# A change to a kernel

A Trainium2 kernel in Tile for eight cores. Each change is traced through the code before it is run; then its result is given, and at the end why.

## The inputs

From the reference program:

~~~python
D_MODEL = 1024
BATCH = 1
SEQ = 1024
DEPTH = 1
CONV_WIDTH = D_MODEL // 2
CONV_K = 3
N_HEADS = 4
HEAD_DIM = D_MODEL // 16
V_DIM = 2 * HEAD_DIM
ATTN_WIDTH = N_HEADS * V_DIM
N_BRANCH = 2
D_FF = 4 * D_MODEL
Q_BLOCK = 128
EPS = 1e-6
IN_WIDTH = 3 * CONV_WIDTH + 3 * ATTN_WIDTH + N_BRANCH * D_MODEL
kernel_name = "hybrid_shortconv_diffattn_alibi_encoder"
_drawn_inputs = setup_float32
def setup_float32(seed: int = 0) -> dict:
    key = jax.random.key(0)
    ks = jax.random.split(key, 12)
    f32 = jnp.float32
    n = lambda k, shp: jax.random.normal(k, shp, dtype=f32)
    return {
        "x": n(ks[0], (BATCH, SEQ, D_MODEL)),
        "w_in": n(ks[1], (DEPTH, D_MODEL, IN_WIDTH)) * D_MODEL ** -0.5,
        "b_gate": 0.01 * n(ks[2], (DEPTH, N_BRANCH, D_MODEL)),
        "conv_w": n(ks[3], (DEPTH, CONV_K, CONV_WIDTH)) * CONV_K ** -0.5,
        "w_conv_out": n(ks[4], (DEPTH, CONV_WIDTH, D_MODEL)) * CONV_WIDTH ** -0.5,
        "lambda_qk": 0.1 * n(ks[5], (DEPTH, 4, HEAD_DIM)),
        "subln_g": 1.0 + 0.02 * n(ks[6], (DEPTH, V_DIM)),
        "w_attn_out": n(ks[7], (DEPTH, ATTN_WIDTH, D_MODEL)) * ATTN_WIDTH ** -0.5,
        "w_o": n(ks[8], (DEPTH, D_MODEL, D_MODEL)) * D_MODEL ** -0.5,
        "norm_g": 1.0 + 0.02 * n(ks[9], (DEPTH, 4, D_MODEL)),
        "w_ff1": n(ks[10], (DEPTH, D_MODEL, D_FF)) * D_MODEL ** -0.5,
        "w_ff2": n(ks[11], (DEPTH, D_FF, D_MODEL)) * D_FF ** -0.5,
    }
def setup_float32(seed=0):
    import zlib
    import numpy as np
    out = dict(_drawn_inputs(seed))
    spreads = {}
    factors = {'b_gate': 8.0, 'subln_g': 5.575}
    for name, (base, spread) in spreads.items():
        noise = np.random.default_rng([zlib.crc32(name.encode()), seed]).standard_normal(out[name].shape)
        drawn = base * np.exp(spread * noise) if base else spread * noise
        out[name] = __import__('jax').numpy.asarray(drawn.astype(out[name].dtype))
    for name, factor in factors.items():
        out[name] = (out[name] * factor).astype(out[name].dtype)
    return out
def setup_inputs():
    return {k: jnp.asarray(v).astype(jnp.bfloat16) for k, v in setup_float32(0).items()}
~~~

## The kernel

This version passes the check below. Lines that stand in the diff are not repeated here, as marked.

~~~python
import numpy as np
# ... lines 2 to 12 stand in the diff
def input_shard_spec():
    return {}
def _tables():
    bf = ml_dtypes.bfloat16
    ident = np.eye(128, dtype=np.float32).astype(bf)
    qaug = np.zeros((33, 1024), np.float32)
    kaug = np.zeros((NH, 33, 1024), np.float32)
    kaug[:, 32, :] = 1.0
    dd = np.zeros((NH, 128, 128), np.float32)
    a = np.arange(128, dtype=np.float32)
    for r in range(8):
        sl = slice(r * 128, (r + 1) * 128)
        qaug[3 * r, sl] = 1.0
        qaug[3 * r + 1, sl] = 1.0
        qaug[3 * r + 2, sl] = a
    for h in range(NH):
        s = 2.0 ** (-8.0 * (h + 1) / NH)
        dd[h] = -s * np.abs(a[:, None] - a[None, :])
        for r in range(8):
            for kb in range(8):
                if r == kb:
                    continue
                sg = 1.0 if r > kb else -1.0
                sl = slice(kb * 128, (kb + 1) * 128)
                kaug[h, 3 * r, sl] = sg * s * a
                kaug[h, 3 * r + 1, sl] = sg * s * 128.0 * (kb - r)
                kaug[h, 3 * r + 2, sl] = -sg * s
    return ident, qaug.astype(bf), kaug.astype(bf), dd.astype(bf)
def kernel(tc, ins, outs):
    nc = tc.nc
    x, out = ins["x"][0], outs[0][0]
    w_in, b_gate, conv_w = ins["w_in"][0], ins["b_gate"][0], ins["conv_w"][0]
    w_co, lqk, subg = ins["w_conv_out"][0], ins["lambda_qk"][0], ins["subln_g"]
    w_ao, w_o, ng = ins["w_attn_out"][0], ins["w_o"][0], ins["norm_g"][0]
    w1, w2 = ins["w_ff1"][0], ins["w_ff2"][0]
    ident_np, qaug_np, kaug_np, dd_np = _tables()
# ... lines 49 to 61 stand in the diff
        pmm = st.enter_context(tc.psum_pool(name="pmm", bufs=5))
        ptr = st.enter_context(tc.psum_pool(name="ptr", bufs=3))
        def mmt(name="mm"):
            return pmm.tile([128, 512], F32, name=name, tag="mm")
        def trt(name="tr"):
# ... lines 67 to 132 stand in the diff
        w1t = [wts.tile([128, 8, 512], BF, name=f"w1_{c}", tag=f"w1_{c}") for c in range(8)]
        wcov = w_co.rearrange("(r t q) c -> t r q c", t=4, q=16)
        waov = w_ao.rearrange("(t p) c -> p t c", p=128)
# ... lines 136 to 168 stand in the diff
            t = wk.tile([128, n], F32, name=name + "t", tag="rst")
            G.tensor_scalar(t[:], ssq, scale, EPS, ALU.mult, ALU.add)
# ... lines 171 to 184 stand in the diff
            ssq = wk.tile([128, 1], F32, name="ssq", tag="ssq", bufs=4)
            S.activation(sqj[:], xt, AF.Square, accum_out=ssq[:])
            return rstd_of(ssq[:], 1, "rx")
        def x_scale(i, r):
            xt = xr[i // 4][:, i % 4, :]
            V.tensor_scalar(xt, xt, r[:], None, ALU.mult)
        def x_tr(i):
            xt = xr[i // 4][:, i % 4, :]
# ... lines 193 to 289 stand in the diff
            for kh in range(2):
                p = mmt("s1")
                inb = (qb // 4 == kh)
                mm = T.matmul(p[:], qT[0:88, qb * 128:(qb + 1) * 128], kT[0:88, kh * 512:(kh + 1) * 512],
                              start=True, stop=not inb)
                if inb:
                    c = (qb % 4) * 128
                    mm = T.matmul(p[:, c:c + 128], ident[:], ddt[:], start=False, stop=True)
                V.reduce_max(mx[:, qb, kh:kh + 1], p[:], axis=AX.X)
            return mm
        def mrow(hf):
            sl = slice(hf * 4, hf * 4 + 4)
            V.tensor_reduce(mneg[:, sl], mx[:, sl, :], AX.X, ALU.max, negate=True)
            p = mmt("mr")
            for t in range(4):
                qb = hf * 4 + t
# ... lines 306 to 315 stand in the diff
                mm = T.matmul(p[:], kT[0:97, kb * 128:(kb + 1) * 128], qT[0:97, hf * 512:(hf + 1) * 512],
                              start=True, stop=not inb)
                if inb:
                    c = (kb % 4) * 128
                    mm = T.matmul(p[:, c:c + 128], ident[:], ddt[:], start=False, stop=True)
                S.activation(pT[hf][:, kb, :], p[:], AF.Exp)
            return mm
        osend = act.tile([128, 8, 128], BF, name="osend")
        def pv(qb):
            hf, t = divmod(qb, 4)
            po = act_t("po")
            for kb in range(8):
                mm = T.matmul(po[:, 0:130], pT[hf][:, kb, t * 128:(t + 1) * 128], vt[:, kb, :],
                              start=(kb == 0), stop=(kb == 7))
            rl = wk.tile([128, 1], F32, name="rl", tag="rl")
            V.reciprocal(rl[:], po[:, 128:129])
            V.tensor_scalar(osend[:, qb, :], po[:, 0:128], rl[:], None, ALU.mult)
            return mm
# ... lines 334 to 407 stand in the diff
        V.tensor_tensor(lp[:], lqb[:, 0::2, :], lqb[:, 1::2, :], ALU.mult)
        ls = cst.tile([128, 2], F32, name="ls")
        V.reduce_sum(ls[:], lp[:], axis=AX.X)
        le = cst.tile([128, 2], F32, name="le")
        S.activation(le[:], ls[:], AF.Exp)
        neglam = cst.tile([128, 1], F32, name="neglam")
        V.scalar_tensor_tensor(neglam[:], le[:, 1:2], -0.2, le[:, 0:1], ALU.add, ALU.subtract)
        g12 = act.tile([128, 1024], BF, name="g12", tag="t6")
        xg2 = act.tile([128, 1024], BF, name="xg2", tag="t7")
        G.tensor_scalar(gb[0][:], gb[0][:], 0.5, None, ALU.mult)
        G.tensor_tensor(g12[:], gb[0][:], gb[1][:], ALU.mult)
        G.tensor_tensor(xg2[:], xo[:], gb[1][:], ALU.mult)
        ccm.__exit__(None, None, None)
        ovw = orv[:].rearrange("p (h j) f -> p h j f", j=2)
        oc = act.tile([128, 4, 128], BF, name="oc")
        V.scalar_tensor_tensor(oc[:], ovw[:, :, 1, :], neglam[:], ovw[:, :, 0, :], ALU.mult, ALU.add)
        osq = act.tile([128, 4, 128], BF, name="osq")
        V.tensor_tensor(osq[:], oc[:], oc[:], ALU.mult)
# ... lines 426 to 444 stand in the diff
        for h in range(4):
            T.transpose(pt[:, h * 128:(h + 1) * 128], oc[:, h, :], ident[:])
        oT = act.tile([128, 4, 128], BF, name="oT")
        V.tensor_scalar(oT[:].rearrange("p a b -> p (a b)"), pt[:, 0:512], sgs[:], None, ALU.mult)
        mg1 = act.tile([128, 8, 128], BF, name="mg1", tag="t1")
        mg = act.tile([128, 8, 128], BF, name="mg", tag="t2")
        for hh in range(2):
            p = mmt("ya")
            for c4 in range(4):
                c = hh * 4 + c4
                for t in range(4):
                    T.matmul(p[:, c4 * 128:(c4 + 1) * 128], wao[:, t, c * 128:(c + 1) * 128], oT[:, t, :],
                             start=(t == 0), stop=(t == 3))
            sl = slice(hh * 4, (hh + 1) * 4)
            V.scalar_tensor_tensor(mg1[:, sl, :], gr[1][:, sl, :], 1.0,
                                   p[:].rearrange("p (c f) -> p c f", c=4), ALU.add, ALU.mult)
            V.tensor_tensor(mg[:, sl, :], mg0[:, sl, :], mg1[:, sl, :], ALU.add)
        cols = [(0, 512), (512, 384), (896, 128)]
        mp = [act_t("mp0"), act_t("mp1"), mmt("mp2")]
        for t in range(4):
            for n in (0, 1):
                a, w = cols[n]
                T.matmul(mp[n][:, 0:w], mg[:, t, :], wo[:, t, a:a + w], start=(t == 0), stop=False)
        for n in range(3):
            a, w = cols[n]
            for t in range(4 if n < 2 else 0, 8):
                T.matmul(mp[n][:, 0:w], mg[:, t, :], wo[:, t, a:a + w], start=(t == 0), stop=(t == 7))
        ms = act.tile([128, 3], F32, name="ms")
        for n in range(3):
            S.activation(sqj[:, 0:cols[n][1]], mp[n][:, 0:cols[n][1]], AF.Square, scale=0.5,
                         accum_out=ms[:, n:n + 1])
# ... lines 476 to 482 stand in the diff
        for n in range(3):
            a, w = cols[n]
            V.scalar_tensor_tensor(h2[:, a:a + w], mp[n][:, 0:w], mr[:], g12[:, a:a + w], ALU.mult, ALU.mult)
            V.tensor_tensor(h2[:, a:a + w], h2[:, a:a + w], xg2[:, a:a + w], ALU.add)
            for c in range(a // 128, (a + w) // 128):
                T.transpose(pt[:, c * 128:(c + 1) * 128], h2[:, c * 128:(c + 1) * 128], ident[:])
# ... lines 489 to 503 stand in the diff
            p = mmt("f1")
            for f in range(4):
                for kt in range(8):
                    T.matmul(p[:, f * 128:(f + 1) * 128], w1t[c][:, kt, f * 128:(f + 1) * 128], hT[:, kt, :],
                             start=(kt == 0), stop=(kt == 7))
            rl_ = wk.tile([128, 512], BF, name="relu", tag="relu")
            S.activation(rl_[:], p[:], AF.Relu)
# ... lines 511 to 542 stand in the diff
~~~

## The check

Each version is built for the chip and then run in the instruction-level simulator with its race detector on. The run must end, and the outputs must be finite and agree with the reference within bounds. A version can fail by a data race, a semaphore race, a deadlock, NaN or inf, wrong values, a read of memory that it has not written, or a refusal by the build. The simulator fills memory that was never written with NaN and refuses most reads of bytes that still belong to an earlier tile. Tile gives a tile its slot at its first write; tiles of one tag take their slots in the order in which the code first writes them, while other ready work may be reordered; a deadlock over slots is found when the kernel is built. The race detector takes semaphore waits and drains, with what follows from them, as order. Queue order serves between TensorE's matmuls and transposes, except in the row-tile case below; on another engine it does not order a compute instruction's write after an earlier compute instruction's read, whatever the distance. It also counts as data races, when nothing orders them, two engines on one PSUM bank and 32-partition quadrant, reads included; two matmuls from different row tiles of one tiling mode into one bank and quadrant; and two Pool instructions in which different Q7 cores both read or both write the same 16 partitions, the cores being counted from each operand's start partition. A wait on an engine's compute instruction covers its earlier compute instructions. Most reads of SBUF or PSUM bytes last written under another tensor's name are refused, padding included.

## Change 1, to the kernel above

~~~diff
--- before.py
+++ after.py
@@ -2,11 +2,17 @@
 import ml_dtypes
 import concourse.bass as bass
 from concourse import mybir
+from concourse.replica_groups import (
+    CoreAddress,
+    get_dma_mask_from_physical,
+    logical_to_physical_core_id,
+)
 BF = mybir.dt.bfloat16
 F32 = mybir.dt.float32
 AF = mybir.ActivationFunctionType
 ALU = mybir.AluOpType
 AX = mybir.AxisListType
+DEPTH = 3
 GROUPS = [list(range(8))]
 NH = 4
 EPS = 1e-6
@@ -49,13 +55,15 @@
     ident_d = nc.inline_tensor(ident_np, name="identtab")
     qaug_d = nc.inline_tensor(qaug_np, name="qaugtab")
     kaug_d = nc.inline_tensor(kaug_np.reshape(NH * 33, 1024), name="kaugtab")
+    q_ = np.arange(128)
+    pair_d = nc.inline_tensor((q_[:, None] % 64 == q_[None, :] % 64).astype(np.float32), name="pairtab")
     dd_d = nc.inline_tensor(dd_np.reshape(NH * 128, 128), name="ddtab")
     V, S, G, T, Y = nc.vector, nc.scalar, nc.gpsimd, nc.tensor, nc.sync
     ET = mybir.EngineType
     from contextlib import ExitStack
     with ExitStack() as st:
         cst = st.enter_context(tc.sbuf_pool(name="cst", bufs=1))
-        big = st.enter_context(tc.sbuf_pool(name="big", bufs=6))
+        big = st.enter_context(tc.sbuf_pool(name="big", bufs=1))
         wts = st.enter_context(tc.sbuf_pool(name="wts", bufs=1))
         act = st.enter_context(tc.sbuf_pool(name="act", bufs=1))
         wk = st.enter_context(tc.sbuf_pool(name="wk", bufs=2))
@@ -67,66 +75,64 @@
             return ptr.tile([128, 1024], BF, name=name, tag="tr")
         def act_t(name="ac"):
             return ptr.tile([128, 512], F32, name=name, tag="tr")
-        vall = big.tile([128, 8, 512], BF, name="vall", tag="big")
         zr = act.tile([128, 4, 128], BF, name="zr")
         gr = [act.tile([128, 8, 128], BF, name=f"gr{n}") for n in range(2)]
         orv = act.tile([128, 8, 128], BF, name="orv")
         ccm = tc.collective(
-            replica_groups=GROUPS, shared_outs=[vall[:], zr[:], gr[0][:], gr[1][:], orv[:]], sems=5)
+            replica_groups=GROUPS, shared_outs=[zr[:], gr[0][:], gr[1][:], orv[:]], sems=4)
         cc = ccm.__enter__()
         st.enter_context(tc.manual_schedule(engines={ET.PE, ET.SP, ET.Activation, ET.DVE}))
-        xr = [big.tile([128, 4, 1024], BF, name=f"xr{hf}", tag="big") for hf in range(2)]
+        xr = [big.tile([128, 4, 1024], BF, name=f"xr{hf}", tag=f"b{hf}") for hf in range(2)]
         def load_x(i):
             Y.dma_start(out=xr[i // 4][:, i % 4, :], in_=x[i * 128:(i + 1) * 128, :])
-        load_x(0)
-        load_x(1)
         pid = Y.partition_id()
         head = pid // 2
-        win = wts.tile([128, 8, 640], BF, name="win", tag="win")
+        win = wts.tile([128, 8, 704], BF, name="win", tag="win")
         w_in_v = w_in.rearrange("(t p) c -> p t c", p=128)
-        bases = [1536, 2048, 512, 2560, 0, 1024]
-        def load_w(gi):
-            Y.dma_start(out=win[:, :, gi * 64:(gi + 1) * 64],
-                        in_=w_in_v[:, :, bass.ds(pid * 64 + bases[gi], 64)])
+        bases = {0: 1536, 64: 2048, 256: 512, 320: 0, 384: 1024}
+        def load_w(c0):
+            Y.dma_start(out=win[:, :, c0:c0 + 64], in_=w_in_v[:, :, bass.ds(pid * 64 + bases[c0], 64)])
         def load_wg(n):
-            Y.dma_start(out=win[:, :, 384 + n * 128:512 + n * 128],
+            Y.dma_start(out=win[:, :, 448 + n * 128:576 + n * 128],
                         in_=w_in_v[:, :, bass.ds(pid * 128 + 3072 + n * 1024, 128)])
         g0 = cst.tile([128, 8], BF, name="g0")
+        ident = cst.tile([128, 128], BF, name="ident")
+        load_x(0)
+        Y.dma_start(out=ident[:], in_=ident_d[:, :])
         G.dma_start(out=g0[:], in_=ng[0, :].rearrange("(t p) -> p t", p=128))
-        ident = cst.tile([128, 128], BF, name="ident")
-        G.dma_start(out=ident[:], in_=ident_d[:, :])
+        load_x(1)
         load_w(0)
-        load_w(1)
+        load_w(64)
         load_x(2)
         load_x(3)
-        load_w(2)
-        load_w(3)
+        Y.dma_start(out=win[:, :, 128:256], in_=w_in_v[:, :, bass.ds(head * 128 + 2560, 128)])
+        load_x(4)
+        load_x(5)
+        load_x(6)
+        load_x(7)
         kT = act.tile([128, 1024], BF, name="kT", tag="t2")
         qT = act.tile([128, 1024], BF, name="qT", tag="t1")
         Y.dma_start(out=qT[64:97, :], in_=qaug_d[:, :])
         Y.dma_start(out=kT[64:97, :], in_=kaug_d[bass.ds(head * 33, 33), :])
         ddt = cst.tile([128, 128], BF, name="ddt")
         Y.dma_start(out=ddt[:], in_=dd_d[bass.ds(head * 128, 128), :])
+        load_wg(0)
+        load_w(320)
+        load_w(384)
+        load_w(256)
         bgb = cst.tile([128, 2], BF, name="bgb")
         Y.dma_start(out=bgb[:], in_=b_gate[:, bass.ds(pid * 128, 128)].rearrange("n p -> p n"))
-        cwb = cst.tile([64, 3], BF, name="cwb")
-        Y.dma_start(out=cwb[:], in_=conv_w[:, bass.ds(pid * 64, 64)].rearrange("n p -> p n"))
-        load_w(4)
-        load_w(5)
-        load_x(4)
-        load_x(5)
-        load_wg(0)
-        load_x(6)
-        load_x(7)
+        cwb = cst.tile([128, 3], BF, name="cwb")
+        for hf in range(2):
+            Y.dma_start(out=cwb[hf * 64:(hf + 1) * 64, :],
+                        in_=conv_w[:, bass.ds(pid * 64, 64)].rearrange("n p -> p n"))
         load_wg(1)
         lqb = cst.tile([128, 4, 64], BF, name="lqb")
-        Y.dma_start(out=lqb[:].rearrange("p a b -> p (a b)"),
-                    in_=lqk.flatten().unsqueeze(0).broadcast_to([128, 256]))
         sgb = cst.tile([128, 1], BF, name="sgb")
-        Y.dma_start(out=sgb[:], in_=subg.rearrange("o p -> p o"))
         xo = act.tile([128, 1024], BF, name="xo")
-        Y.dma_start(out=xo[:], in_=x[bass.ds(pid * 128, 128), :])
-        gb = [cst.tile([128, 1024], BF, name=f"gb{gi}") for gi in (1, 2, 3)]
+        pairt = cst.tile([128, 128], F32, name="pairt")
+        gb3 = cst.tile([128, 512], BF, name="gb3")
+        gb = [cst.tile([128, 1024], BF, name=f"gb{gi}") for gi in (1, 2)]
         wco = wts.tile([128, 4, 1024], BF, name="wco")
         wao = wts.tile([128, 4, 1024], BF, name="wao")
         wo = wts.tile([128, 8, 1024], BF, name="wo", tag="wo")
@@ -136,33 +142,19 @@
         wov = w_o.rearrange("(t p) c -> p t c", p=128)
         w1v = w1.rearrange("(t p) c -> p t c", p=128)
         w2v = w2.rearrange("(t p) c -> p t c", p=128)
-        todo = []
-        for t in range(4):
-            todo.append((wco[:, t, :], wcov[t]))
-        for gi in (1, 2, 3):
-            todo.append((gb[gi - 1][:], ng[gi, :].unsqueeze(0).broadcast_to([128, 1024])))
-        for t in range(4):
-            todo.append((wao[:, t, :], waov[:, t, :]))
-        for t in range(8):
-            todo.append((wo[:, t, :], wov[:, t, :]))
-        for c in range(8):
-            for k in range(4):
-                todo.append((w1t[c][:, 2 * k:2 * k + 2, :], w1v[:, 2 * k:2 * k + 2, c * 512:(c + 1) * 512]))
-        def pump(inst, n=1):
-            for _ in range(n):
-                if not todo:
-                    return
-                o, i = todo.pop(0)
-                d = Y.dma_start(out=o, in_=i)
-                if inst is not None:
-                    tc.add_manual_dep(d.ins, inst.ins.name,
-                                      mybir.DependencyInfo(mybir.DependencyClass.Sync,
-                                                           mybir.DependencyReason.DATA), reason="pace")
+        flight = []
+        def paced(o, i):
+            d = Y.dma_start(out=o, in_=i)
+            if len(flight) >= DEPTH:
+                tc.add_manual_dep(d.ins, flight[-DEPTH].ins.name,
+                                  mybir.DependencyInfo(mybir.DependencyClass.Sync,
+                                                       mybir.DependencyReason.DATA), reason="pace")
+            flight.append(d)
         half = cst.tile([128, 1], F32, name="half")
         V.memset(half[:], -0.5)
-        inner = act.tile([64, 1026], BF, name="inner", tag="t4")
-        V.memset(inner[:, 0:1], 0.0)
-        V.memset(inner[:, 1025:1026], 0.0)
+        inner = act.tile([128, 514], BF, name="inner", tag="t4")
+        V.memset(inner[0:64, 0:1], 0.0)
+        V.memset(inner[64:128, 513:514], 0.0)
         vt = act.tile([128, 8, 130], BF, name="vt", tag="t7")
         V.memset(vt[:, :, 128:130], 1.0)
         def rstd_of(ssq, n, name, scale=1.0 / 1024):
@@ -171,14 +163,7 @@
             r = wk.tile([128, n], F32, name=name, tag="rstr", bufs=4)
             G.tensor_tensor(r[:], t[:], half[:].broadcast_to([128, n]), ALU.pow)
             return r
-        def fold_pool(c0, n):
-            G.tensor_tensor(win[:, :, c0:c0 + n], win[:, :, c0:c0 + n],
-                            g0[:].unsqueeze(2).broadcast_to([128, 8, n]), ALU.mult)
-        g0f = cst.tile([128, 8], F32, name="g0f")
-        V.tensor_copy(g0f[:], g0[:])
-        for kt in range(8):
-            V.tensor_scalar(win[:, kt, 0:128], win[:, kt, 0:128], g0f[:, kt:kt + 1], None, ALU.mult)
-        uT = [big.tile([128, 8, 512], BF, name=f"uT{h}", tag="big") for h in range(2)]
+        uT = [big.tile([128, 8, 512], BF, name=f"uT{h}", tag=f"b{2 + h}") for h in range(2)]
         sqj = act.tile([128, 1024], BF, name="sqj")
         def x_stat(i):
             xt = xr[i // 4][:, i % 4, :]
@@ -193,97 +178,90 @@
             p = trt()
             for kt in range(8):
                 m = T.transpose(p[:, kt * 128:(kt + 1) * 128], xt[:, kt * 128:(kt + 1) * 128], ident[:])
-            V.tensor_copy(uT[i // 4][:, :, (i % 4) * 128:(i % 4 + 1) * 128],
-                          p[:].rearrange("p (k r) -> p k r", k=8))
+            V.tensor_tensor(uT[i // 4][:, :, (i % 4) * 128:(i % 4 + 1) * 128],
+                            p[:].rearrange("p (k r) -> p k r", k=8),
+                            g0[:].unsqueeze(2).broadcast_to([128, 8, 128]), ALU.mult)
             return m
         def proj_mm(p, c0, hf, a=0, n=512, ks=range(8)):
             for kt in ks:
                 m = T.matmul(p[:, a:a + n], win[:, kt, c0:c0 + 128], uT[hf][:, kt, a:a + n],
                              start=(kt == 0), stop=(kt == 7))
             return m
-        bcv = act.tile([128, 1024], BF, name="bcv", tag="t3")
-        vsend = act.tile([128, 8, 64], BF, name="vsend")
         def qk_evac(p, hf):
             sl = slice(hf * 512, (hf + 1) * 512)
             S.activation(qT[0:64, sl], p[0:64, :], AF.Copy, scale=0.125)
             V.tensor_copy(kT[0:64, sl], p[64:128, :])
-        def v_tr(hf):
-            pt = trt("vt")
-            for t in range(4):
-                T.transpose(pt[:, t * 128:(t + 1) * 128],
-                            bcv[:, hf * 512 + t * 128:hf * 512 + (t + 1) * 128], ident[:])
-            V.tensor_copy(vsend[:, hf * 4:(hf + 1) * 4, :],
-                          pt[:, 0:512].rearrange("p (t c) -> p t c", t=4)[:, :, 64:128])
-        def conv_evac(p, hf):
-            cs = wk.tile([64, 512], BF, name="cs", tag="cs")
-            S.activation(cs[:], p[64:128, :], AF.Copy)
-            V.tensor_tensor(inner[:, 1 + hf * 512:513 + hf * 512], cs[:], p[0:64, :], ALU.mult)
+        def v_mm(p, i):
+            hf, t = divmod(i, 4)
+            for kt in range(8):
+                m = T.matmul(p[:, t * 128:(t + 1) * 128], uT[hf][:, kt, t * 128:(t + 1) * 128],
+                             win[:, kt, 128:256], start=(kt == 0), stop=(kt == 7))
+            return m
+        def v_evac(p, hf):
+            S.activation(vt[:, hf * 4:(hf + 1) * 4, 0:128], p[:].rearrange("p (t c) -> p t c", t=4), AF.Copy)
+        def conv_mm(p, c0, ks=range(8)):
+            for kt in ks:
+                for hf in range(2):
+                    T.matmul(p[hf * 64:(hf + 1) * 64, :], win[:, kt, c0:c0 + 64], uT[hf][:, kt, :],
+                             start=(kt == 0), stop=(kt == 7))
         gT = [act.tile([128, 8, 128], BF, name=f"gT{n}") for n in range(2)]
         bgs = cst.tile([128, 2], F32, name="bgs")
         def gate_evac(p, n, hf):
             S.activation(gT[n][:, hf * 4:(hf + 1) * 4, :].rearrange("p a b -> p (a b)"), p[:],
                          AF.Tanh, scale=0.5, bias=bgs[:, n:n + 1])
-        pq = mmt("pq")
-        rs = {}
-        for i in range(4):
-            rs[i] = x_stat(i)
-        for i in range(5):
-            if i < 4:
-                x_scale(i, rs[i])
-                x_tr(i)
-            if i >= 1:
-                proj_mm(pq, 0, 0, (i - 1) * 128, 128)
-        fold_pool(128, 128)
-        rs[4] = x_stat(4)
-        fold_pool(256, 128)
-        rs[5] = x_stat(5)
-        fold_pool(384, 128)
-        rs[6] = x_stat(6)
-        rs[7] = x_stat(7)
-        fold_pool(512, 128)
-        qk_evac(pq, 0)
+        def gate_mm(p, n, hf, ks=range(8)):
+            return proj_mm(p, 448 + n * 128, hf, ks=ks)
+        for hf in range(2):
+            pq = mmt("pq")
+            pv_ = mmt("pv")
+            rs = {}
+            for i in range(4):
+                rs[i] = x_stat(hf * 4 + i)
+            for i in range(4):
+                x_scale(hf * 4 + i, rs[i])
+                x_tr(hf * 4 + i)
+                if i >= 1:
+                    proj_mm(pq, 0, hf, (i - 1) * 128, 128)
+                if i >= 2:
+                    v_mm(pv_, hf * 4 + i - 2)
+            proj_mm(pq, 0, hf, 384, 128)
+            v_mm(pv_, hf * 4 + 2)
+            qk_evac(pq, hf)
+            v_mm(pv_, hf * 4 + 3)
+            v_evac(pv_, hf)
         V.tensor_scalar(bgs[:], bgb[:], 0.5, None, ALU.mult)
-        cws = cst.tile([64, 3], F32, name="cws")
+        cws = cst.tile([128, 3], F32, name="cws")
         V.tensor_copy(cws[:], cwb[:])
-        pb = mmt("pb")
-        m = proj_mm(pb, 128, 0)
-        pump(m, 2)
-        V.tensor_copy(bcv[:, 0:512], pb[:])
-        pc = mmt("pc")
-        m = proj_mm(pc, 256, 0)
-        pump(m, 2)
-        conv_evac(pc, 0)
-        v_tr(0)
-        x_scale(4, rs[4])
-        x_tr(4)
-        x_scale(5, rs[5])
-        x_tr(5)
-        pg = mmt("pg")
-        m = proj_mm(pg, 384, 0)
-        pump(m, 2)
-        gate_evac(pg, 0, 0)
-        x_scale(6, rs[6])
-        x_tr(6)
-        x_scale(7, rs[7])
-        x_tr(7)
-        pg = mmt("pg")
-        m = proj_mm(pg, 512, 0)
-        pump(m, 2)
-        gate_evac(pg, 1, 0)
-        pq = mmt("pq")
-        m = proj_mm(pq, 0, 1)
-        pump(m, 1)
-        qk_evac(pq, 1)
-        pb = mmt("pb")
-        m = proj_mm(pb, 128, 1)
-        V.tensor_copy(bcv[:, 512:1024], pb[:])
-        pc = mmt("pc")
-        m = proj_mm(pc, 256, 1)
-        conv_evac(pc, 1)
-        v_tr(1)
-        inc = cc.remote_dma_broadcast_einops(vall[:], vsend[:].rearrange("p t c -> p (t c)"),
-                                             remote_sem=cc.sems[0], repeat="R p f -> S p R f")
-        cc.wait_inc(cc.sems[0], inc, acquire=[vall[:]])
+        w2t = [None] * 8
+        def load_w2(c):
+            if c < 6:
+                t = big.tile([128, 4, 1024], BF, name=f"w2_{c}", tag=f"b{c}")
+            else:
+                t = wts.tile([128, 4, 1024], BF, name=f"w2_{c}", tag=f"w1_{c - 6}")
+            w2t[c] = t
+            for k in range(2):
+                paced(t[:, 2 * k:2 * k + 2, :], w2v[:, c * 4 + 2 * k:c * 4 + 2 * k + 2, :])
+        pT = [big.tile([128, 8, 512], BF, name=f"pT{hf}", tag=f"b{4 + hf}") for hf in range(2)]
+        for t in range(4):
+            paced(wco[:, t, :], wcov[t])
+        paced(xo[:], x[bass.ds(pid * 128, 128), :])
+        paced(lqb[:].rearrange("p a b -> p (a b)"), lqk.flatten().unsqueeze(0).broadcast_to([128, 256]))
+        paced(sgb[:], subg.rearrange("o p -> p o"))
+        for t in range(2):
+            paced(wao[:, 2 * t:2 * t + 2, :], waov[:, 2 * t:2 * t + 2, :])
+        for gi in (1, 2):
+            paced(gb[gi - 1][:], ng[gi, :].unsqueeze(0).broadcast_to([128, 1024]))
+        for t in range(4):
+            paced(wo[:, 2 * t:2 * t + 2, :], wov[:, 2 * t:2 * t + 2, :])
+        for c in range(8):
+            for k in range(2):
+                paced(w1t[c][:, 4 * k:4 * k + 4, :], w1v[:, 4 * k:4 * k + 4, c * 512:(c + 1) * 512])
+        paced(pairt[:], pair_d[:, :])
+        for n in range(2):
+            paced(gb3[n * 64:(n + 1) * 64, :],
+                  ng[3, n * 512:(n + 1) * 512].unsqueeze(0).broadcast_to([64, 512]))
+        load_w2(0)
+        load_w2(1)
         mx = act.tile([128, 8, 2], F32, name="mx")
         mneg = act.tile([128, 8], BF, name="mneg")
         def s1(qb):
@@ -306,10 +284,7 @@
                 T.matmul(p[:, t * 128:(t + 1) * 128], mneg[:, qb:qb + 1].broadcast_to([128, 128]),
                          ident[:], start=True, stop=True)
             V.tensor_copy(qT[96:97, hf * 512:(hf + 1) * 512], p[96:97, :])
-        pT = {}
         def s2(hf, kbs):
-            if hf not in pT:
-                pT[hf] = big.tile([128, 8, 512], BF, name=f"pT{hf}", tag="big")
             for kb in kbs:
                 p = mmt("s2")
                 inb = (kb // 4 == hf)
@@ -334,74 +309,87 @@
         s1(0)
         s1(1)
         pg = mmt("pg")
-        proj_mm(pg, 384, 1, ks=range(0, 4))
+        gate_mm(pg, 0, 0)
+        gate_evac(pg, 0, 0)
         s1(2)
-        m = s1(3)
-        proj_mm(pg, 384, 1, ks=range(4, 8))
+        s1(3)
+        pg = mmt("pg")
+        gate_mm(pg, 0, 1)
         gate_evac(pg, 0, 1)
-        inc = cc.remote_dma_broadcast_einops(gr[0][:], gT[0][:], remote_sem=cc.sems[2],
+        inc = cc.remote_dma_broadcast_einops(gr[0][:], gT[0][:], remote_sem=cc.sems[1],
                                              rearrange="R p S f -> S p R f")
-        cc.wait_inc(cc.sems[2], inc, acquire=[gr[0][:]])
+        cc.wait_inc(cc.sems[1], inc, acquire=[gr[0][:]])
         mrow(0)
         s1(4)
-        pump(m, 2)
-        m = s1(5)
-        pump(m, 2)
-        vpid = V.partition_id()
-        vh = (vpid // 2) * 2
-        for j in range(2):
-            V.tensor_copy(vt[:, :, j * 64:(j + 1) * 64],
-                          vall[:, bass.ds(vh + j, 1), :].rearrange("p o (k c) -> p (o k) c", k=8))
-        s2(0, range(0, 3))
-        m = s1(6)
-        pump(m, 2)
-        s2(0, range(3, 5))
+        ph = mmt("ph")
+        conv_mm(ph, 320)
+        hcs = act.tile([128, 512], BF, name="hcs")
+        S.activation(hcs[:], ph[:], AF.Copy)
+        s2(0, range(0, 2))
+        s1(5)
+        ph = mmt("ph")
+        conv_mm(ph, 384)
+        V.tensor_tensor(inner[:, 1:513], hcs[:], ph[:], ALU.mult)
+        V.tensor_copy(inner[0:64, 513:514], inner[64:128, 1:2])
+        V.tensor_copy(inner[64:128, 0:1], inner[0:64, 512:513])
+        s2(0, range(2, 4))
+        s1(6)
+        pb = mmt("pb")
+        conv_mm(pb, 256)
+        bcs = act.tile([128, 512], BF, name="bcs", tag="t3")
+        S.activation(bcs[:], pb[:], AF.Copy)
+        cv = act.tile([128, 512], F32, name="cv", tag="hb0")
+        zT = act.tile([64, 8, 128], BF, name="zT", tag="t6")
+        s2(0, range(4, 6))
         s1(7)
-        m = s2(0, range(5, 8))
-        pump(m, 2)
+        s2(0, range(6, 8))
         mrow(1)
-        cv = act.tile([64, 1024], F32, name="cv", tag="t5")
-        zT = act.tile([64, 8, 128], BF, name="zT", tag="t6")
-        V.tensor_scalar(cv[:], inner[:, 0:1024], cws[:, 0:1], None, ALU.mult)
-        V.scalar_tensor_tensor(cv[:], inner[:, 1:1025], cws[:, 1:2], cv[:], ALU.mult, ALU.add)
-        V.scalar_tensor_tensor(cv[:], inner[:, 2:1026], cws[:, 2:3], cv[:], ALU.mult, ALU.add)
-        V.tensor_tensor(zT[:].rearrange("p a b -> p (a b)"), cv[:], bcv[0:64, :], ALU.mult)
+        V.tensor_scalar(cv[:], inner[:, 0:512], cws[:, 0:1], None, ALU.mult)
+        V.scalar_tensor_tensor(cv[:], inner[:, 1:513], cws[:, 1:2], cv[:], ALU.mult, ALU.add)
+        V.scalar_tensor_tensor(cv[:], inner[:, 2:514], cws[:, 2:3], cv[:], ALU.mult, ALU.add)
+        for hf in range(2):
+            sl = slice(hf * 64, (hf + 1) * 64)
+            V.tensor_tensor(zT[:, hf * 4:(hf + 1) * 4, :].rearrange("p a b -> p (a b)"), cv[sl, :], bcs[sl, :],
+                            ALU.mult)
         inc = cc.remote_dma_broadcast_einops(zr[:], zT[:].rearrange("p s f -> p (s f)"),
-                                             remote_sem=cc.sems[1],
+                                             remote_sem=cc.sems[0],
                                              rearrange="R (t q) (S f) -> S (R q) t f", sizes={"t": 4, "q": 16})
-        cc.wait_inc(cc.sems[1], inc, acquire=[zr[:]])
+        cc.wait_inc(cc.sems[0], inc, acquire=[zr[:]])
+        pg = mmt("pg")
+        gate_mm(pg, 1, 0)
+        gate_evac(pg, 1, 0)
         pv(0)
+        pv(1)
         s2(1, range(0, 2))
-        m = pv(1)
-        pump(m, 2)
+        pv(2)
         s2(1, range(2, 4))
-        m = pv(2)
-        pump(m, 1)
+        pv(3)
         s2(1, range(4, 6))
-        m = pv(3)
-        pump(m, 1)
+        pg = mmt("pg")
+        gate_mm(pg, 1, 1, ks=range(0, 4))
         s2(1, range(6, 8))
+        gate_mm(pg, 1, 1, ks=range(4, 8))
         for qb in range(4, 8):
             pv(qb)
-        inc = cc.remote_dma_broadcast_einops(orv[:], osend[:], remote_sem=cc.sems[4],
+        inc = cc.remote_dma_broadcast_einops(orv[:], osend[:], remote_sem=cc.sems[3],
                                              rearrange="R p S f -> S p R f")
-        cc.wait_inc(cc.sems[4], inc, acquire=[orv[:]])
-        pg = mmt("pg")
-        m = proj_mm(pg, 512, 1)
+        cc.wait_inc(cc.sems[3], inc, acquire=[orv[:]])
         gate_evac(pg, 1, 1)
-        inc = cc.remote_dma_broadcast_einops(gr[1][:], gT[1][:], remote_sem=cc.sems[3],
+        inc = cc.remote_dma_broadcast_einops(gr[1][:], gT[1][:], remote_sem=cc.sems[2],
                                              rearrange="R p S f -> S p R f")
-        cc.wait_inc(cc.sems[3], inc, acquire=[gr[1][:]])
+        cc.wait_inc(cc.sems[2], inc, acquire=[gr[1][:]])
         mg0 = act.tile([128, 8, 128], BF, name="mg0")
         for hh in range(2):
             p = mmt("yc")
             for c4 in range(4):
                 c = hh * 4 + c4
                 for t in range(4):
-                    m = T.matmul(p[:, c4 * 128:(c4 + 1) * 128], wco[:, t, c * 128:(c + 1) * 128], zr[:, t, :],
-                                 start=(t == 0), stop=(t == 3))
+                    T.matmul(p[:, c4 * 128:(c4 + 1) * 128], wco[:, t, c * 128:(c + 1) * 128], zr[:, t, :],
+                             start=(t == 0), stop=(t == 3))
             V.scalar_tensor_tensor(mg0[:, hh * 4:(hh + 1) * 4, :], gr[0][:, hh * 4:(hh + 1) * 4, :], 1.0,
                                    p[:].rearrange("p (c f) -> p c f", c=4), ALU.add, ALU.mult)
+        for c in range(2, 6):
+            load_w2(c)
         sgs = cst.tile([128, 1], F32, name="sgs")
         V.tensor_scalar(sgs[:], sgb[:], 0.8, None, ALU.mult)
         lp = cst.tile([128, 2, 64], F32, name="lp")
@@ -426,19 +414,6 @@
         oss = act.tile([128, 4], F32, name="oss")
         V.reduce_sum(oss[:], osq[:], axis=AX.X)
         orr = rstd_of(oss[:], 4, "orr", scale=1.0 / 128)
-        pump(m, 100)
-        w2t = []
-        for c in range(8):
-            if c < 6:
-                t = big.tile([128, 4, 1024], BF, name=f"w2_{c}", tag="big")
-            else:
-                t = wts.tile([128, 4, 1024], BF, name=f"w2_{c}", tag=f"w1_{c - 6}")
-            w2t.append(t)
-        def load_w2(c):
-            for k in range(2):
-                Y.dma_start(out=w2t[c][:, 2 * k:2 * k + 2, :], in_=w2v[:, c * 4 + 2 * k:c * 4 + 2 * k + 2, :])
-        for c in range(6):
-            load_w2(c)
         for h in range(4):
             V.tensor_scalar(oc[:, h, :], oc[:, h, :], orr[:, h:h + 1], None, ALU.mult)
         pt = trt("ot")
@@ -476,7 +451,8 @@
         msum = act.tile([128, 1], F32, name="msum")
         V.reduce_sum(msum[:], ms[:], axis=AX.X)
         mr = rstd_of(msum[:], 1, "mr")
-        hb = act.tile([128, 1024], F32, name="hb", tag="t5")
+        hb = [act.tile([128, 512], F32, name=f"hb{g}", tag=f"hb{g}") for g in range(2)]
+        hss = act.tile([128, 2], F32, name="hss")
         h2 = act.tile([128, 1024], BF, name="h2", tag="t3")
         pt = trt("ht")
         hT = act.tile([128, 8, 128], BF, name="hT", tag="t4")
@@ -489,15 +465,20 @@
             if n != 1:
                 b0 = 0 if n == 0 else 512
                 V.tensor_copy(hT[:, b0 // 128:b0 // 128 + 4, :].rearrange("p a b -> p (a b)"), pt[:, b0:b0 + 512])
-        for n in range(3):
-            a, w = cols[n]
-            V.scalar_tensor_tensor(hb[:, a:a + w], mp[n][:, 0:w], mr[:], gb[0][:, a:a + w], ALU.mult, ALU.mult)
-        V.tensor_tensor(hb[:], hb[:], xo[:], ALU.add)
-        hss = act.tile([128, 1], F32, name="hss")
-        S.activation(sqj[:], hb[:], AF.Square, accum_out=hss[:])
-        msh = act.tile([128, 1], F32, name="msh")
-        V.tensor_scalar(msh[:], hss[:], 1.0 / 1024, EPS, ALU.mult, ALU.add)
-        em = act.tile([128, 1], F32, name="em")
+        for g in range(2):
+            for n in range(3):
+                a, w = cols[n]
+                i, b = (0, a) if n == 0 else (1, a - 512)
+                dst = hb[g][i * 64:(i + 1) * 64, b:b + w]
+                src = slice(g * 64, (g + 1) * 64)
+                V.scalar_tensor_tensor(dst, mp[n][src, 0:w], mr[src, :], gb[0][src, a:a + w], ALU.mult, ALU.mult)
+                V.tensor_tensor(dst, dst, xo[src, a:a + w], ALU.add)
+            S.activation(sqj[:, 0:512], hb[g][:], AF.Square, accum_out=hss[:, g:g + 1])
+        ph = act_t("hs")
+        T.matmul(ph[:, 0:2], pairt[:], hss[:], start=True, stop=True)
+        msh = act.tile([128, 2], F32, name="msh")
+        V.tensor_scalar(msh[:], ph[:, 0:2], 1.0 / 1024, EPS, ALU.mult, ALU.add)
+        em = act.tile([128, 2], F32, name="em")
         V.scalar_tensor_tensor(em[:], msh[:], EPS, msh[:], ALU.mult, ALU.mult)
         aT = wts.tile([128, 32, 128], BF, name="aT", tag="win")
         for c in range(8):
@@ -511,32 +492,45 @@
             V.tensor_tensor(aT[:, c * 4:(c + 1) * 4, :].rearrange("p a b -> p (a b)"), rl_[:], rl_[:], ALU.mult)
         load_w2(6)
         load_w2(7)
-        fp = [act_t("fp0"), act_t("fp1"), mmt("fp2")]
-        for n in range(3):
-            a, w = cols[n]
+        oall = wts.tile([128, 2, 8, 512], BF, name="oall", tag="wo")
+        G.memset(oall[:].rearrange("p g r c -> p (g r c)"), 0.0)
+        ob = act.tile([128, 2, 512], BF, name="ob", tag="t6")
+        fs = act.tile([128, 2], F32, name="fs")
+        ccm = tc.collective(replica_groups=GROUPS, shared_outs=[oall[:]], sems=2)
+        cc = ccm.__enter__()
+        outv = out.rearrange("(r g q) (n c) -> g n q r c", g=2, q=64, n=2)
+        for g in range(2):
+            fp = mmt("fp")
             for t in range(32):
-                T.matmul(fp[n][:, 0:w], aT[:, t, :], w2t[t // 4][:, t % 4, a:a + w],
-                         start=(t == 0), stop=(t == 31))
-        fs = act.tile([128, 3], F32, name="fs")
-        for n in range(3):
-            a, w = cols[n]
-            S.activation(sqj[:, 0:w], fp[n][:, 0:w], AF.Square, accum_out=fs[:, n:n + 1])
-        fsum = act.tile([128, 1], F32, name="fsum")
-        V.reduce_sum(fsum[:], fs[:], axis=AX.X)
-        fr0 = act.tile([128, 1], F32, name="fr0")
-        G.tensor_scalar(fr0[:], fsum[:], 1.0 / 1024, em[:], ALU.mult, ALU.add)
-        fr = act.tile([128, 1], F32, name="fr")
-        G.tensor_tensor(fr[:], fr0[:], half[:], ALU.pow)
-        ob = act.tile([128, 1024], BF, name="ob", tag="t6")
-        oall = wts.tile([128, 8, 1024], BF, name="oall", tag="wo")
-        for n in range(3):
-            a, w = cols[n]
-            t = wk.tile([128, 512], BF, name="fo", tag="fo")
-            V.scalar_tensor_tensor(t[:, 0:w], fp[n][:, 0:w], fr[:], gb[2][:, a:a + w], ALU.mult, ALU.mult)
-            V.tensor_tensor(ob[:, a:a + w], t[:, 0:w], hb[:, a:a + w], ALU.add)
-        with tc.collective(replica_groups=GROUPS, shared_outs=[oall[:]], sems=1) as cc:
-            inc = cc.remote_dma_broadcast_einops(oall[:], ob[:], remote_sem=cc.sems[0],
-                                                 repeat="R p f -> S p R f")
-            cc.wait_inc(cc.sems[0], inc, acquire=[oall[:]])
-        for r in range(8):
-            Y.dma_start(out=out[r * 128:(r + 1) * 128, :], in_=oall[:, r, :])
+                for n in range(2):
+                    T.matmul(fp[n * 64:(n + 1) * 64, :], aT[:, t, g * 64:(g + 1) * 64],
+                             w2t[t // 4][:, t % 4, n * 512:(n + 1) * 512], start=(t == 0), stop=(t == 31))
+            S.activation(sqj[:, 0:512], fp[:], AF.Square, accum_out=fs[:, g:g + 1])
+            pf = act_t("fst")
+            T.matmul(pf[:, 0:1], pairt[:], fs[:, g:g + 1], start=True, stop=True)
+            fr0 = act.tile([128, 1], F32, name=f"fr0{g}")
+            V.tensor_scalar(fr0[:], pf[:, 0:1], 1.0 / 1024, em[:, g:g + 1], ALU.mult, ALU.add)
+            fr = act.tile([128, 1], F32, name=f"fr{g}")
+            G.tensor_tensor(fr[:], fr0[:], half[:], ALU.pow)
+            t_ = wk.tile([128, 512], BF, name="fo", tag="fo")
+            V.scalar_tensor_tensor(t_[:], fp[:], fr[:], gb3[:], ALU.mult, ALU.mult)
+            V.tensor_tensor(ob[:, g, :], t_[:], hb[g][:], ALU.add)
+            for arm in tc.SwitchCoreId([ET.Pool], n=128):
+                me = arm.logical % 8
+                if me:
+                    peer = logical_to_physical_core_id(arm.logical - me, arm.node_id_4)
+                    to = CoreAddress.from_physical(peer)
+                    mask = get_dma_mask_from_physical(arm.pa.phys, peer)
+                    cc.remote_dma(oall[:, g, me, :], ob[:, g, :], remote_sem=cc.sems[g],
+                                  pid=to.pnc, routing_id=to.rid, dma_engine_mask=mask)
+                else:
+                    cc.wait_entry_barrier(synchronizes=[oall[:, g]])
+                    total = 0
+                    for r in range(1, 8):
+                        src = logical_to_physical_core_id(arm.logical + r, arm.node_id_4)
+                        total += bin(get_dma_mask_from_physical(src, arm.pa.phys)).count("1")
+                    cc.wait_inc(cc.sems[g], total, acquire=[oall[:, g]])
+            for n in range(2):
+                Y.dma_start(out=outv[g, n, :, 0, :], in_=ob[n * 64:(n + 1) * 64, g, :])
+                Y.dma_start(out=outv[g, n, :, 1:8, :], in_=oall[n * 64:(n + 1) * 64, g, 1:8, :])
+        ccm.__exit__(None, None, None)
~~~

### Trace

1. Hunks in order.
 - Imports, `DEPTH = 3`, `pairtab`. `big` goes from six slots of one tag to one slot each of b0..b5.
 - `vall` goes; the first collective has 4 outputs and 4 semaphores. `win` widens to 704 columns, with new loads.
 - `todo`/`pump` become `paced`. `inner` becomes [128, 514]. The g0 fold moves from `win` to `uT`.
 - V is projected locally (`v_mm`, `v_evac`). The convolution runs in two 64-partition halves (`conv_mm`). Gates and w2 loads are reordered.
 - `hb` becomes two [128, 512] tiles, tags hb0 and hb1; sums go through a `pairt` matmul.
 - The tail uses `fp` halves, a second collective with 2 semaphores, `SwitchCoreId`, a gather to core 0, and new output DMAs.

2. Columns of `win`. Before: q 1536, k 2048, 512 (the output factor), v 2560, then 0 and 1024. Now c0=0 takes 1536, 64 takes 2048, 128:256 takes head*128+2560, 256 takes 512, 320 takes 0, 384 takes 1024, and the gates sit at 448 and 576, ending at 704. The old V came from cores `vh + j`, which is pid*64 for pid = 2*head+j, or head*128 onward. The columns agree, and removing `vall` also removes its only wait.

3. Is the fold equivalent? `p[:].rearrange("p (k r) -> p k r", k=8)` has feature k*128+p, and g0 is loaded as "(t p) -> p t". The product has one PSUM input and one SBUF input, which VectorE allows. It closes.

4. V projection. For i=0, `v_mm` writes `pv_[:, 0:128]` with kt 0..7; i=2 writes 256:384; i=3 writes 384:512. Each `start=True` clears the written bits of the whole bank. Does that hurt a finished group? The Trainium skill's PSUM page says that only bits are cleared and data stays, and each group finishes its eight matmuls before the next starts. `pq` is a different bank. `v_evac` reads all 512 columns after i=3. Rows are tokens, as the old `vt` had; columns 128:130 come from the memset. Sound.

5. Convolution. `conv_mm` interleaves hf=0 on partitions 0:64 and hf=1 on 64:128 in one bank. K is 128, so these are column tiles of one row tile, and `start` clears only the quadrants written. Neither group disturbs the other.
 - Halo: `inner[0:64, 513]` must be token 512, which is `inner[64:128, 1]`; `inner[64:128, 0]` must be token 511, which is `inner[0:64, 512]`. Both copies say so, and the two zero ends are memset.
 - `cv` reads 0:512, 1:513, 2:514, all written. `hcs` times `ph` has one PSUM input. `cv[sl]` and `bcs[sl]` start in the same quadrant; `zT[:, hf*4:...]` restores token blocks 0..7.

6. Slots and order. b0/b1: `xr`, then w2_0/w2_1. b2/b3: `uT`, then w2_2/w2_3. b4/b5: `pT`, then w2_4/w2_5. The first two loads are traced after all x transposes, the other four after the last gate matmul and `pv(7)`. `paced` makes the n-th DMA wait for the (n-3)-th, always earlier, so no cycle arises. Can SP block on something that needs a later SP load? w2_0 needs the x transposes, whose inputs are queued before it; w2_2..5 need work fed by loads queued earlier. No.
 - t6 runs zT, g12, ob; t3 bcs, h2; hb0 cv, hb[0]; all in code order. Space: `big` stays at 48 KiB, `win` grows 1 KiB, `pairt` and `hcs` add 1.5 KiB, and `vsend`, `cs`, `g0f` and a `gb` go; net growth is not visible.

7. Semaphores of the first collective: gr0 uses sems[1], zr sems[0], orv sems[3], gr1 sems[2], each with its own increment and wait. No index reaches 4.

8. `hb`. For g=0, n=0: rows 0:64, columns 0:512 go to `hb[0][0:64]`. n=1: a=512, w=384 goes to `hb[0][64:128, 0:384]`. n=2 goes to 384:512. For g=1, sources are rows 64:128. Every byte falls to exactly one pair of g and n.
 - `V.tensor_tensor(dst, dst, xo[src, ...])` has two SBUF inputs: g=0 with n=1, 2 starts at partitions 64 and 0, g=1 with n=0 at 0 and 64. Is this refused or a hang? The Trainium skill's VectorE page describes such a pair as able to hang with a later Vector instruction, and says that the compiler back end refuses a `tensor_tensor` of that kind. Tile, however, makes the later instructions wait, outside critical sections and staggered loops, and neither encloses this line. The hang closes; a refusal by the checked build is a residual risk, since Tile's handling implies that the form is accepted.

9. `pairt`: element (k, m) is 1 when k%64 equals m%64, so both partitions q and q+64 receive the row total. `ph[:, 0:2]` therefore gives token g*64+q in column g; `em[:, g:g+1]` matches. It is an fp32 matmul of K=128, N=2, legal, and `pairt` is loaded before. `ph` takes a "tr" slot: mp0, mp1 and ht occupy three, and their readers precede the matmul's input in the traced order or do not depend on it. PE reaches it before `f1`, and `hss` needs nothing from `f1`. No cycle.

10. Final matmul. `aT[:, t, g*64:(g+1)*64]` gives 64 tokens; n=0 and n=1 fill partitions 0:64 and 64:128 with separate column tiles. `gb3` has the same layout, and `ob[:, g, :]` adds `hb[g]`. `pf` and `fr` follow step 9. Values agree algebraically.

11. Gather. `G.memset(oall...)` is the first write to tag wo and must follow the `wo` matmuls; both tiles are 16 KiB. It is traced before the collective is entered, so it precedes the peers' writes if entry announces the outputs. Peers 1..7 write `oall[:, g, me, :]` on core 0, disjoint slots. Core 0 waits on sems[g] for the summed mask bits; the sender computes its mask with (self, peer), the receiver with (src, self), the same pair. Each semaphore has one wait, and g=0 and g=1 do not share.
 - Does a peer's send wait for core 0's entry? The body of `remote_dma` is not printed, so this is not decided here. The core 0 arm has `wait_entry_barrier`, and `acquire` covers the slice read afterwards. Peers need nothing that core 0 sends in the switch, so no hang is visible.

12. Output. Row r*128+g*64+q matches `outv`. Core 0 stores slot 0 from `ob` and 1..7 from `oall`, all written. Cores 1..7 store their own rows in block 0 and zeros elsewhere. Would that be wrong values? It would if every core's output were compared; the memset keeps those outputs finite, and the printed lines do not settle which core counts. The code consistently treats core 0 as the one delivering the result.

13. Weighing: no certain fault follows from the printed lines. Residual risks, in order met: the mixed-quadrant `tensor_tensor` refused at build, the switch and remote DMA arms, then the zeros on cores 1..7. The riskiest new access is the peers' write into `oall`; against core 0's later accesses it is closed by `cc.wait_inc(cc.sems[g], total, acquire=[oall[:, g]])`. A pass is the forecast.

Verdict before the run: it passes the check (chance of passing: 66 in 100).

### Result

The version passed the check.

## Why change 1 passed

A near version deadlocked:

~~~text
concourse.bass_interp.DeadlockException: Deadlock detected!
Tile xg2_908 (needed by I-911, InstTensorTensor from kernel.py::405) is waiting for a slot of tag 't7' of pool 'act' (bufs=1); all of that tag's slots are held by vt_183.
Tile s2_679 (needed by I-680, InstMatmult from kernel.py::291) is waiting for a slot of tag 'mm' of pool 'pmm' (bufs=5); all of that tag's slots are held by pb_658, s2_608, s2_612, s2_643, s2_647.
Tile w2_4_516 (needed by I-517, InstDMACopy from kernel.py::147) is waiting for a slot of tag 'big' of pool 'big' (bufs=6); all of that tag's slots are held by uT0_185, uT1_186, w2_0_504, w2_1_507, w2_2_510, w2_3_513.
[cut]
~~~

From that version to this one (the hunks that bear on the fault; 2 others are left out):

~~~diff
--- before.py
+++ after.py
@@ -64,5 +64,5 @@
     with ExitStack() as st:
         cst = st.enter_context(tc.sbuf_pool(name="cst", bufs=1))
-        big = st.enter_context(tc.sbuf_pool(name="big", bufs=6))
+        big = st.enter_context(tc.sbuf_pool(name="big", bufs=1))
         wts = st.enter_context(tc.sbuf_pool(name="wts", bufs=1))
         act = st.enter_context(tc.sbuf_pool(name="act", bufs=1))
@@ -83,5 +83,5 @@
         cc = ccm.__enter__()
         st.enter_context(tc.manual_schedule(engines={ET.PE, ET.SP, ET.Activation, ET.DVE}))
-        xr = [big.tile([128, 4, 1024], BF, name=f"xr{hf}", tag="big") for hf in range(2)]
+        xr = [big.tile([128, 4, 1024], BF, name=f"xr{hf}", tag=f"b{hf}") for hf in range(2)]
         def load_x(i):
             Y.dma_start(out=xr[i // 4][:, i % 4, :], in_=x[i * 128:(i + 1) * 128, :])
@@ -164,5 +164,5 @@
             G.tensor_tensor(r[:], t[:], half[:].broadcast_to([128, n]), ALU.pow)
             return r
-        uT = [big.tile([128, 8, 512], BF, name=f"uT{h}", tag="big") for h in range(2)]
+        uT = [big.tile([128, 8, 512], BF, name=f"uT{h}", tag=f"b{2 + h}") for h in range(2)]
         sqj = act.tile([128, 1024], BF, name="sqj")
         def x_stat(i):
@@ -236,5 +236,5 @@
         def load_w2(c):
             if c < 6:
-                t = big.tile([128, 4, 1024], BF, name=f"w2_{c}", tag="big")
+                t = big.tile([128, 4, 1024], BF, name=f"w2_{c}", tag=f"b{c}")
             else:
                 t = wts.tile([128, 4, 1024], BF, name=f"w2_{c}", tag=f"w1_{c - 6}")
@@ -242,5 +242,5 @@
             for k in range(2):
                 paced(t[:, 2 * k:2 * k + 2, :], w2v[:, c * 4 + 2 * k:c * 4 + 2 * k + 2, :])
-        pT = [big.tile([128, 8, 512], BF, name=f"pT{hf}", tag="big") for hf in range(2)]
+        pT = [big.tile([128, 8, 512], BF, name=f"pT{hf}", tag=f"b{4 + hf}") for hf in range(2)]
         for t in range(4):
             paced(wco[:, t, :], wcov[t])
@@ -261,6 +261,6 @@
             paced(gb3[n * 64:(n + 1) * 64, :],
                   ng[3, n * 512:(n + 1) * 512].unsqueeze(0).broadcast_to([64, 512]))
-        for c in range(6):
-            load_w2(c)
+        load_w2(0)
+        load_w2(1)
         mx = act.tile([128, 8, 2], F32, name="mx")
         mneg = act.tile([128, 8], BF, name="mneg")
@@ -389,4 +389,6 @@
             V.scalar_tensor_tensor(mg0[:, hh * 4:(hh + 1) * 4, :], gr[0][:, hh * 4:(hh + 1) * 4, :], 1.0,
                                    p[:].rearrange("p (c f) -> p c f", c=4), ALU.add, ALU.mult)
+        for c in range(2, 6):
+            load_w2(c)
         sgs = cst.tile([128, 1], F32, name="sgs")
         V.tensor_scalar(sgs[:], sgb[:], 0.8, None, ALU.mult)
~~~

Slot turnover in `big` was the easiest place to break. Tags b4 and b5 hold first `pT`, then w2_4 and w2_5. Only `load_w2(0)` and `load_w2(1)` are traced before the scores; `for c in range(2, 6):` stands after `pv(7)`, the last gate matmul and `mg0`. Each w2 tile thus follows its slot's last reader.

The near version traced all six loads before `pT`'s first write, on one tag with six slots. The message shows uT0, uT1 and w2_0 to w2_3 holding all six while w2_4 waits. The deciding rule is the check's: tiles of one tag are first written in code order. `pT` could therefore not be written before w2_4 and w2_5, which needed `uT` released. `uT`'s last readers, the second-gate matmuls, stand on TensorE behind `s2` matmuls. The message has `s2_679` out of `mm` slots, four of the five held by older s2 tiles. Their only readers are the `AF.Exp` writes into `pT`, and these cannot have run, because `pT` is not among the six holders of tag `big`. `xg2_908` on `vt_183` is a consequence: `pv` had not run.

Moving the late loads breaks the cycle. New tags alone, with w2_4 still ahead of `pT` on b4, would leave a cycle, since `pT` would then wait for w2_4's last reader, a final matmul that itself depends on `pT` (not run). The build found this, so nothing reached a chip.

The trace in hindsight. The forecast was right. No step's conclusion is false. One phrase in step 11 is: the memset is not the first write to tag `wo`, which the `wo` weights hold first, but the first write of `oall`, that tag's second tile. Step 6 decided it: b4 and b5 take `pT` before w2_4 and w2_5, and the four late loads come after `pv(7)`. It did not spell out the score PSUM slots that would close a cycle. The run settles step 8's doubt for the checked build only: it accepted the `tensor_tensor` with starts 0 and 64, whereas the Trainium skill's VectorE page says the compiler back end refuses one. It also settles that the gather and the zeros of step 12 satisfy this check. Step 11's entry order rested on unprinted code.

To carry over. When prefetch loads share a slot tag with later-written tiles, list the first writes in code order and confirm that no load waiting on a live tile precedes a tile needed to release it.
